# A change to a kernel

A Trainium2 kernel in Tile. Each change is traced through the code before it is run; then its result is given, and at the end why.

## The inputs

From the reference program:

~~~python
D_MODEL = 1024
BATCH = 1
SEQ = 1024
DEPTH = 1
DEC_BATCH = 1
DEC_SEQ = 32
PAST_LEN = 512
CHUNK = 64
H_A = 4
DK_A = 128
DV_A = 256
GATE_RANK = 16
GATE_TAU = 16.0
H_B = 8
HD_B = 64
BAND_CHUNKS = 8
REL_CLIP = 128
D_FF = 2816
CONV_W = 3
PLE_DIM = 256
EPS = 1e-6
QK_A = H_A * DK_A
V_A = H_A * DV_A
W_B = H_B * HD_B
REACH = BAND_CHUNKS * CHUNK
IN_SIZES = (QK_A, QK_A, V_A, V_A, GATE_RANK, W_B, W_B, W_B, D_MODEL, D_MODEL)
N_IN = sum(IN_SIZES)
kernel_name = 'hybrid_gla_chunkband_stream_step'
_drawn_inputs = setup_inputs
def setup_inputs(seed: int = 0) -> dict:
    key = jax.random.key(seed)
    ks = iter(jax.random.split(key, 32))
    nrm = lambda shape, scale: scale * jax.random.normal(next(ks), shape, jnp.float32)
    gain = lambda shape: 1.0 + nrm(shape, 0.01)
    lc = min(REACH, PAST_LEN)
    return {
        'x_prompt': nrm((BATCH, SEQ, D_MODEL), 1.0),
        'x_sample': nrm((DEC_BATCH, DEC_SEQ, D_MODEL), 1.0),
        'cache_attn_k': nrm((DEPTH, DEC_BATCH, lc, H_B, HD_B), 1.0),
        'cache_attn_v': nrm((DEPTH, DEC_BATCH, lc, H_B, HD_B), 1.0),
        'state_gla': nrm((DEPTH, DEC_BATCH, H_A, DK_A, DV_A), 1.0),
        'state_conv': nrm((DEPTH, DEC_BATCH, CONV_W - 1, D_FF), 1.0),
        'p_prompt': nrm((DEPTH, BATCH, SEQ, PLE_DIM), 1.0),
        'p_sample': nrm((DEPTH, DEC_BATCH, DEC_SEQ, PLE_DIM), 1.0),
        'g_pre_mix': gain((DEPTH, D_MODEL)),
        'w_in': nrm((DEPTH, D_MODEL, N_IN), D_MODEL ** -0.5),
        'w_a2': nrm((DEPTH, GATE_RANK, QK_A), GATE_RANK ** -0.5),
        'b_a2': nrm((DEPTH, QK_A), 0.1),
        'g_gla': gain((DEPTH, V_A)),
        'rel_bias': nrm((DEPTH, H_B, 2 * REL_CLIP + 1), 0.1),
        'w_br_a': nrm((DEPTH, V_A, D_MODEL), V_A ** -0.5),
        'w_br_b': nrm((DEPTH, W_B, D_MODEL), W_B ** -0.5),
        'w_out': nrm((DEPTH, D_MODEL, D_MODEL), D_MODEL ** -0.5),
        'g_post_mix': gain((DEPTH, D_MODEL)),
        'g_pre_ffn': gain((DEPTH, D_MODEL)),
        'w_up': nrm((DEPTH, D_MODEL, 2 * D_FF), D_MODEL ** -0.5),
        'conv_w': nrm((DEPTH, CONV_W, D_FF), CONV_W ** -0.5),
        'conv_b': nrm((DEPTH, D_FF), 0.02),
        'w_down': nrm((DEPTH, D_FF, D_MODEL), D_FF ** -0.5),
        'g_post_ffn': gain((DEPTH, D_MODEL)),
        'g_pre_ple': gain((DEPTH, D_MODEL)),
        'w_ple_gate': nrm((DEPTH, D_MODEL, D_MODEL), D_MODEL ** -0.5),
        'w_ple': nrm((DEPTH, PLE_DIM, D_MODEL), PLE_DIM ** -0.5),
        'g_post_ple': gain((DEPTH, D_MODEL)),
    }
def setup_inputs(seed=0):
    import zlib
    import numpy as np
    out = dict(_drawn_inputs(seed))
    spreads = {}
    factors = {'g_pre_mix': 3.649,
     'g_gla': 36.903,
     'rel_bias': 19.592,
     'g_post_mix': 35.787,
     'g_pre_ffn': 32.343,
     'conv_b': 21.021,
     'g_post_ffn': 196.482,
     'g_pre_ple': 193.336,
     'g_post_ple': 200.0,
     'cache_attn_k': 8.0,
     'cache_attn_v': 8.0,
     'state_conv': 4.205}
    for name, (base, spread) in spreads.items():
        noise = np.random.default_rng([zlib.crc32(name.encode()), seed]).standard_normal(out[name].shape)
        drawn = base * np.exp(spread * noise) if base else spread * noise
        out[name] = __import__('jax').numpy.asarray(drawn.astype(out[name].dtype))
    for name, factor in factors.items():
        out[name] = (out[name] * factor).astype(out[name].dtype)
    return out
~~~

## The kernel

This version passes the check below. Parts that the changes do not touch are left out, as marked.

~~~python
import contextlib
import numpy as np
import concourse.bass as bass
import concourse.bacc as bacc
import concourse.tile as tile
from concourse import mybir
from concourse.bass_utils import run_bass_kernel_spmd
from concourse.masks import make_identity
F32 = mybir.dt.float32
F32R = mybir.dt.float32r
U8 = mybir.dt.uint8
AF = mybir.ActivationFunctionType
ALU = mybir.AluOpType
P = 128
D = 1024
KT = 8
NP = 1024
NS = 32
T = NP + NS
# ... lines 20 to 23 left out
FT = 22
# ... lines 25 to 36 left out
EVB = 5
# ... lines 38 to 84 left out
UP_PLAIN = 4
WS_ENG = (0, 0, 0, 0)
# ... lines 87 to 93 left out
def emit(tc, a):
    nc = tc.nc
    ve, ac, po, pe, dma = nc.vector, nc.scalar, nc.gpsimd, nc.tensor, nc.sync
    uid = [0]
    E3 = (ve, ac, po)
# ... lines 99 to 101 left out
    def pool(name, bufs=1, side="left"):
        return tc.alloc_tile_pool(name=name, bufs=bufs, side=side, reuse_waits="tile")
    def tl(p, shape, dt=F32, tag=None, bufs=None):
        tag = tag or nm("t")
        kw = {} if bufs is None else {"bufs": bufs}
        return p.tile(list(shape), dt, name=nm(tag), tag=tag, **kw)
    psum = tc.alloc_tile_pool(name="psum", bufs=1, space=bass.MemoryType.PSUM, reuse_waits="tile")
    banks = list(PS_BAND)
    dram = tc.alloc_tile_pool(name="dram", bufs=1, space=bass.MemoryType.DRAM)
# ... lines 111 to 114 left out
    def repsum(spec):
        nonlocal psum
        psum.release()
        psum = tc.alloc_tile_pool(name=nm("psum"), bufs=1, space=bass.MemoryType.PSUM, reuse_waits="tile")
        banks[:] = spec
    def ps_mm():
        return tl(psum, [P, 512], tag="mm", bufs=banks[0])
    def ps_two():
        return tl(psum, [P, 2, 512], tag="two", bufs=banks[2])
    def ps_one():
        return tl(psum, [P, 512], tag="one", bufs=banks[1])
    cst = pool("cst")
    wp = pool("wp")
    ev = pool("ev")
    def evt():
        return tl(ev, [P, T], tag="ev", bufs=EVB)
    vec = tl(cst, [P, N_VEC], tag="vec")
    onesM = tl(cst, [P, P], tag="onesM")
    po.memset(onesM, 1.0 / D)
    onesH = tl(cst, [P, P], tag="onesH")
    po.memset(onesH, 1.0 / 256)
    ones = {}
    for key, t in (("D", onesM), ("H", onesH)):
        ones[key] = tl(cst, [P, P], F32R, tag="ones" + key + "r")
        ac.activation(ones[key], t, AF.Copy)
# ... lines 140 to 146 left out
    def rstd(s, rows=P):
        c, a = next((c, a) for c, (a, b) in enumerate(CHUNKS) if a <= s.start and s.stop <= b)
# ... lines 149 to 153 left out
    def raw_weight(dt=F32):
        return tl(wp, [P, 2, T // 2], dt, tag="raw", bufs=2).rearrange("p j t -> p (j t)")[:, : KT * P].rearrange("p (k c) -> p k c", c=P)
    def weights(src, eng=po, parts=1):
        raw = raw_weight()
        n = KT // parts
        for i in range(0, KT, n):
            dma.dma_start(raw[:, i : i + n], src[:, i : i + n])
        n = min(n, KT // 2)
        hi, lo = [], []
        with tc.high_priority():
            for i in range(0, KT, n):
                if i % (KT // 2) == 0:
                    hi.append(tl(wp, [P, KT // 2, P], F32R, tag="whi", bufs=4))
                    lo.append(tl(wp, [P, KT // 2, P], F32R, tag="wlo", bufs=4))
                b, d = slice(i, i + n), slice(i % 4, i % 4 + n)
                ac.activation(hi[-1][:, d], raw[:, b], AF.Copy)
                eng.tensor_tensor(lo[-1][:, d], raw[:, b], hi[-1][:, d], op=ALU.subtract)
        return hi, lo
    def passes(src, count, eng):
        kept = {}
        order = list(range(count))
        while True:
            for i, n in enumerate(order):
# ... lines 177 to 179 left out
                for m in order[: max(0, i - 1)]:
                    kept.pop(m, None)
            order = order[-2:] + order[-3::-1]
    def product(ps, hi, lo, blocks, xh, xl, first=True, last=True):
        n = len(blocks)
        for i, (b, kt) in enumerate(blocks):
            h, l = hi[b // 4][:, b % 4], lo[b // 4][:, b % 4]
# ... lines 187 to 189 left out
    def split_hi_lo(hi, lo, src):
        ac.activation(hi, src, AF.Copy)
        ve.tensor_tensor(lo, src, hi, op=ALU.subtract)
    def log_exp():
        tc.keep_in_program_order(ac.preload_act_table_set("natural_log_exp_and_others"))
    def inv_rms(out, acc, sel, tmp, nb=2, more=(), split=False):
        n = acc.shape[-1]
        ps = ps_one()[:, :n]
# ... lines 198 to 205 left out
        else:
            for i, t in enumerate((acc, *more)):
# ... lines 208 to 211 left out
        ac.activation(y0, y0, AF.Exp, scale=-0.5)
        ve.tensor_tensor(t, y0, y0, op=ALU.mult)
        ve.scalar_tensor_tensor(t, t, -0.5, ps, op0=ALU.mult, op1=ALU.mult)
        ve.scalar_tensor_tensor(out, t, 1.5, y0, op0=ALU.add, op1=ALU.mult)
    def sum_squares(acc, i, src, eps_term, tmp, add=ve):
# ... lines 217 to 226 left out
    d_pl = tl(dram, [8, P, T], tag="d_pl")
# ... lines 228 to 251 left out
    for n in range(KT):
        hi, lo = wple[n // 4]
        z = evt()
        for c in range(NC):
            s = chunk(c)
            ps = ps_mm()[:, : s.stop - s.start]
            product(ps, hi, lo, [(2 * (n % 4) + k, k) for k in range(2)], lambda k: ph[:, k, s], lambda k: pl[:, k, s])
# ... lines 259 to 266 left out
    for kt in range(KT):
# ... lines 268 to 271 left out
        if kt % 2:
            po.tensor_tensor(q, x, x, op=ALU.mult)
# ... lines 274 to 277 left out
        elif kt > 1:
            ve.tensor_tensor(accx, accx, x, op=ALU.add)
    import contextlib
    def hpri(f):
        return tc.high_priority() if f else contextlib.nullcontext()
    log_exp()
    for c in range(NC):
        s = chunk(c)
        inv_rms(rstd(s), accx[:, s], "D", st, split=NS_START)
    st.release()
    pp.release()
    HT, HC, HK = T // 2, T // 4, KT // 2
    FH = FT // 2
    wd = a["w_down"]
    d_s = tl(dram, [4, KT // 2, P, FH, P], tag="d_s")
    PIECES = ((0, 4), (4, 8), (8, FH))
    def down_sums():
        def step(d, src, j):
            if src[0] == "sum":
                x = d_s[src[1], j]
# ... lines 298 to 306 stand in the diff
            for d, src in group:
                for j in range(KT // 2):
                    step(d, src, j)
                    yield
            have.update(d for d, src in group)
    sums_left = down_sums()
    def project(n, evac):
        next(sums_left, None)
        hi, lo = weights(a["w_in"][n])
        for c in range(NC):
            s = chunk(c)
            ps = ps_mm()[:, : s.stop - s.start]
            product(ps, hi, lo, [(k, k) for k in range(KT)], lambda k: xh[:, k, s], lambda k: xl[:, k, s])
            with tc.high_priority():
                evac(ps, s)
    def to_tile(t):
        return lambda ps, s: ve.tensor_tensor(t[:, s], ps, rstd(s), op=ALU.mult)
    ap = pool("ap")
    d_alr = tl(dram, [80, T], F32R, tag="d_alr")
    alr = evt()[:16]
# ... lines 327 to 334 left out
        ps = ps_mm()[:48, : s.stop - s.start]
# ... lines 336 to 341 left out
    ast = tl(ev, [P, T], F32R, tag="ev", bufs=EVB)[:80]
    po.memset(ast.bitcast(F32), 0.0)
# ... lines 344 to 346 left out
    po.dma_start(d_alr, ast)
    ap.release()
    d_ob = tl(dram, [4, P, T], tag="d_ob")
    bp = pool("bp")
    def band_project(hp):
        split = [[tl(bp, [P, w], F32R, tag=f"{x}{hd}") for x, w in (("qs", T), ("kh", T + 512), ("kl", T + 512))] for hd in range(2)]
        kf, qf, vf = evt(), evt(), evt()
# ... lines 354 to 374 left out
        ps = ps_one()
# ... lines 376 to 381 left out
    def band_head(hp, hd, qf, kf, kc, split, vs, ob, sums):
# ... lines 383 to 387 left out
        for part, src in ((slice(0, T), kf), (slice(T, T + 512), kc)):
            ac.activation(kh[r, part], src[r], AF.Copy)
            E3[KLL].tensor_tensor(kl[r, part], src[r], kh[r, part], op=ALU.subtract)
# ... lines 391 to 397 left out
        po.memset(bias[64:128, NS : NS + 64], NEG)
        po.memset(bias[0:64, NS + 576 : NS + 640], NEG)
        def probs(q0, nq, k0, w, b0):
# ... lines 401 to 415 left out
            with hp_if(HPF & 4):
                ac.activation(s, s, AF.Exp, scale=-1.0, bias=sm[:nq], accum_out=sums[:nq, q0 // P : q0 // P + 1])
            return s
        def transposed(parts, nq, out):
            tp = ps_one()
            for i, (s, k0, n) in enumerate(parts):
# ... lines 422 to 431 left out
        def pair(t):
# ... lines 433 to 449 left out
            def third():
# ... lines 451 to 454 left out
                for i, (k, j0, j1) in enumerate(work):
# ... lines 456 to 479 left out
    d_ga = tl(dram, [8, P, T], tag="d_ga")
    d_gb = tl(dram, [8, P, T], tag="d_gb")
    todo_gates = [(n, w, d) for n in range(8) for w, d in ((GA0, d_ga), (GB0, d_gb))]
    def gates(cnt):
        for n, w0, dst in todo_gates[:cnt]:
            g = evt()
            project(w0 + n, to_tile(g))
            ac.activation(g, g, AF.Sigmoid)
            dma.dma_start(dst[n], g)
        del todo_gates[:cnt]
    d_inv = tl(dram, [4, 2, 9 * P], tag="d_inv")
    for hp in range(4):
        qf, kf, kc, split, vs = band_project(hp)
        ob = evt()
        if PSL and hp == 3:
            repsum(PSL)
        sums = [tl(bp, [P, 9], tag="sums", bufs=2) for hd in range(2)]
        work = []
        for hd in range(2):
            po.memset(sums[hd], 1.0)
            work += band_head(hp, hd, qf, kf, kc, split[hd], vs, ob, sums[hd])
# ... lines 501 to 507 left out
        ps = ps_one()
        for hd in range(2):
            ve.reciprocal(sums[hd], sums[hd])
            pe.transpose(ps[:9, hd * P : hd * P + P], sums[hd], ident)
# ... lines 512 to 514 left out
        if NORM == 1:
            rb = evt()
# ... lines 517 to 524 left out
    d_oa = tl(dram, [8, P, T], tag="d_oa")
    d_sr = tl(dram, [8, P, T], tag="d_sr")
# ... lines 527 to 529 left out
    def constants():
# ... lines 531 to 533 left out
        for l in range(7):
            m = 1 << l
            mf = tl(gp, [P, 64], tag="mf", bufs=2)
            po.memset(mf, 1.0)
            v = mf.rearrange("p (n m) -> p n m", m=m)
            pat = [[-2 * m, 64 // m], [0, m]]
            po.affine_select(out=v, in_=v, pattern=pat, compare_op=ALU.is_ge, fill=0.0, base=0, channel_multiplier=1)
            pat = [[2 * m, 64 // m], [0, m]]
            po.affine_select(out=v, in_=v, pattern=pat, compare_op=ALU.is_ge, fill=0.0, base=m - 1, channel_multiplier=-1)
# ... lines 543 to 545 left out
        for i in range(2):
            scores.append(tl(gp, [P, P], tag=f"scores{i}"))
            po.memset(scores[i], 0.0)
        scores_s = tl(gp, [NS, NS], tag="scores_s")
        po.memset(scores_s, 0.0)
# ... lines 551 to 553 left out
    def gla_project(h):
# ... lines 555 to 558 left out
        for part in (ORD0 if h == 0 else ORD):
            if part == "q":
                project(Q0 + h, lambda ps, s: ve.scalar_tensor_tensor(q[:, s], ps, float(P ** -0.5), rstd(s), op0=ALU.mult, op1=ALU.mult))
            elif part == "k":
                project(K0 + h, to_tile(k))
            elif part == "r":
                gla_rest(h)
            elif part == "v":
                vf.append(evt())
# ... lines 568 to 579 left out
    def gla_rest(h):
        for j in range(2):
            r = evt()
# ... lines 583 to 585 left out
    def gla_head(h, q, k, vt):
        nonlocal wa2
        b = tl(gp, [P, T], tag="b", bufs=B_BUFS)
        ua, ub, alr = evt(), evt(), tl(ev, [P, T], F32R, tag="ev", bufs=EVB)[:80]
        if wa2 is None:
            wa2 = tl(gp, [80, 512], F32R, tag="wa2")
            raw = tl(gp, [80, 512], tag="wa2f")
            po.memset(raw, 0.0)
            for i in range(0, 80, 32):
                dma.dma_start(raw[i : i + 16], a["w_a2"])
            ac.activation(wa2, raw, AF.Copy)
            ve.tensor_tensor(wa2[64:80], raw[64:80], wa2[64:80], op=ALU.subtract)
        po.dma_start(alr, d_alr)
# ... lines 599 to 604 left out
        ac.activation(ua, ua, AF.Exp, scale=-1.0)
        ac.activation(ua, ua, AF.Ln, bias=1.0)
# ... lines 607 to 614 left out
        ac.activation(qo, qo, AF.Exp, scale=1.0 / TAU)
# ... lines 616 to 711 left out
    for kt in range(4):
        t = evt()
        dma.dma_start(t, d_ob[kt])
        if NORM == 2:
            rb = evt()
# ... lines 717 to 720 left out
    d_tb = tl(dram, [8, P, T], tag="d_tb")
    for n2 in range(4):
        hi, lo = weights(a["w_br_b"][n2])
        for i in range(2):
            n = 2 * n2 + i
            g = evt()
            dma.dma_start(g, d_gb[n])
            for c in range(NC):
                s = chunk(c)
                ps = ps_mm()[:, : s.stop - s.start]
                product(ps, hi, lo, [(4 * i + k, k) for k in range(4)], lambda k: bh[:, k, s], lambda k: bl[:, k, s])
                ve.tensor_tensor(g[:, s], ps, g[:, s], op=ALU.mult)
            dma.dma_start(d_tb[n], g)
    bo.release()
    gp.release()
    psum.release()
    psum = tc.alloc_tile_pool(name="psum_wide", bufs=1, space=bass.MemoryType.PSUM, reuse_waits="tile")
    banks[:] = [MODE, 8 - MODE, 0]
    op = pool("op")
    oa = [[tl(op, [P, T], F32R, tag=f"oa{kt}{x}") for x in "hl"] for kt in range(KT)]
    for kt in range(KT):
        t = evt()
        for c in ((None,) if kt < 6 else range(NC)):
# ... lines 744 to 749 stand in the diff
    for n in range(KT):
        hi, lo = weights(a["w_br_a"][n])
        g, t = evt(), evt()
        dma.dma_start(g, d_ga[n])
        dma.dma_start(t, d_tb[n])
        for c in range(NC):
            s = chunk(c)
            ps = ps_mm()[:, : s.stop - s.start]
            product(ps, hi, lo, [(k, k) for k in range(KT)], lambda k: oa[k][0][:, s], lambda k: oa[k][1][:, s])
# ... lines 759 to 764 stand in the diff
    d_hn = tl(dram, [8, P, T], tag="d_hn")
    hh, hl = mh, ml
    zp = pool("zp", side="right")
    wo = pool("wo", side="right")
    def split_into(p, src, n, eng=ve):
        raw = raw_weight()
        dma.dma_start(raw, src)
        hi, lo = [], []
        for b in (slice(0, KT // 2), slice(KT // 2, KT)):
            hi.append(tl(p, [P, KT // 2, P], F32R, tag="ahi", bufs=n))
            lo.append(tl(p, [P, KT // 2, P], F32R, tag="alo", bufs=n))
            ac.activation(hi[-1], raw[:, b], AF.Copy)
            eng.tensor_tensor(lo[-1], raw[:, b], hi[-1], op=ALU.subtract)
        return hi, lo
    def pairs(t):
        return [t[:, k : k + 2] for k in range(0, KT, 2)]
    def newton(out, ps, tmp):
        y, t = [tl(tmp, [P, CW], tag=n, bufs=1) for n in ("y0", "y1")]
        ac.activation(y, ps, AF.Ln)
        ac.activation(y, y, AF.Exp, scale=-0.5)
        ve.tensor_tensor(t, y, y, op=ALU.mult)
        ve.scalar_tensor_tensor(t, t, -0.5, ps, op0=ALU.mult, op1=ALU.mult)
        ve.scalar_tensor_tensor(out, t, 1.5, y, op0=ALU.add, op1=ALU.mult)
# ... lines 788 to 804 left out
    def norm_steps(tmp, c, z, acc, g, resid, keep, g_next, dst, spill=None):
# ... lines 806 to 837 left out
        for i in range(KT // 2):
# ... lines 839 to 844 left out
            po.dma_start(both(keep, i), zs[i])
# ... lines 846 to 856 left out
        for i in range(KT // 2):
            times(i, g_next, rstd(s))
            if spill is not None:
                po.dma_start(both(spill, i), zs[i])
# ... lines 861 to 882 left out
    for c in range(NC):
# ... lines 884 to 886 left out
        for n in range(KT):
            hi, lo = wout[n]
            ps = ps_mm()
            product(ps[:, :CW], hi, lo, [(k, k) for k in range(KT)], lambda k: mh[:, k, s], lambda k: ml[:, k, s])
# ... lines 891 to 902 left out
    one, two = slice(0, HT), slice(HT, T)
    d_b = tl(dram, [8 * FH, P, HT], tag="d_b")
# ... lines 905 to 907 left out
    def up_buffers(f):
        gx = tl(fp, [P, GW], tag="gx", bufs=3)
        av = tl(fp, [P, T], tag="av", bufs=3)
        po.memset(gx[:, 0:2], 0.0)
        po.tensor_copy(gx[:, NP + 2 : NP + 4], convst[:, f])
        return gx, av
    def activate(f, gx, av):
# ... lines 915 to 920 left out
        po.tensor_copy(convo[:, f, 0:2], gx[:, NP : NP + 2])
        po.tensor_copy(convo[:, f, 2:4], gx[:, GW - 2 : GW])
# ... lines 923 to 926 left out
        for d, x in ((B11, one), (B12, two)) if f % 2 == 0 else ((B21, one), (B22, two)):
            po.dma_start(d[i], av[:, x])
    def row_sums(i, tile):
        x, y = tile(), tile()
        for t, k, d in ((x, 0, B12), (x, 1, B11), (y, 0, B22), (y, 1, B21)):
            po.dma_start(t[:, k], d[i])
        yield
        for o, p, q, op, d in ((x[:, 1], x[:, 1], x[:, 0], ALU.subtract, T1), (x[:, 0], x[:, 0], y[:, 0], ALU.subtract, T3),
                               (y[:, 0], y[:, 0], x[:, 1], ALU.add, T2), (y[:, 1], y[:, 1], y[:, 0], ALU.subtract, T4)):
            ve.tensor_tensor(o, p, q, op=op)
            po.dma_start(d[i], o)
            yield
    def hn_tile():
        return tl(sp, [P, 2, HT], tag="hn", bufs=2)
    def plain_out(gx, av, j, s, ps):
        if j:
            ac.activation(av[:, s], ps, AF.Copy)
        elif s.stop <= NP:
# ... lines 945 to 949 left out
    def up_one(f):
        gx, av = up_buffers(f)
        for j in range(2):
            hi, lo = weights(a["w_up"][f + FT * (1 - j)], ve)
            for c in range(NC):
                s = chunk(c)
                ps = ps_mm()[:, : s.stop - s.start]
                product(ps, hi, lo, [(k, k) for k in range(KT)], lambda k: hh[:, k, s], lambda k: hl[:, k, s])
                plain_out(gx, av, j, s, ps)
        return gx, av
    def up_plain():
        bufs = {}
        steps = [(f, j, c) for cs in ((0, 1), (2,)) for f in range(3) for j in range(2) for c in cs]
        for i, (f, j, c) in enumerate(steps):
# ... lines 964 to 968 left out
            hi, lo = wup[f, j]
            product(ps, hi, lo, [(k, k) for k in range(KT)], lambda k: hh[:, k, s], lambda k: hl[:, k, s])
            if i < 9:
                norm_part(UP_STEPS[i])
            elif i >= 11:
# ... lines 974 to 982 left out
    def quarter_rows(k):
# ... lines 984 to 986 left out
        return b[0][:, one], b[0][:, two], b[1][:, one], b[1][:, two]
# ... lines 988 to 990 left out
        ve.tensor_tensor(l, t, h, op=ALU.subtract)
    def quarter_sums():
        for n in ("t1", "t2"):
            XS[n] = [tl(sp, [P, HK, HT], F32R, tag=n + x) for x in "hl"]
        for k in range(HK):
            b11, b12, b21, b22 = quarter_rows(k)
            t1, t2 = [tl(sp, [P, HT], tag="xs", bufs=2) for i in range(2)]
            ve.tensor_tensor(t1, b12, b11, op=ALU.subtract)
            ve.tensor_tensor(t2, b22, t1, op=ALU.subtract)
            quarter_split("t1", k, t1)
# ... lines 1001 to 1009 left out
    def quarter_last():
        XS["b11"] = [t[:, up1, one] for t in (hh, hl)]
        XS["b21"] = [t[:, up2, one] for t in (hh, hl)]
        XS["b22"] = [t[:, up2, two] for t in (hh, hl)]
        XS["t4"] = [t[:, up1, two] for t in (hh, hl)]
# ... lines 1015 to 1022 left out
    def up_strassen(f, ahead=None):
        raw = [raw_weight(), raw_weight() if f == UP_PLAIN else tl(sw, [P, KT, P], tag="sraw", bufs=2)]
        for r, n in zip(raw, (f, FT + f)):
            dma.dma_start(r, a["w_up"][n])
        a11, a12, a21, a22 = raw[0][:, up1], raw[0][:, up2], raw[1][:, up1], raw[1][:, up2]
# ... lines 1028 to 1040 left out
        def mul(ps, w, n, first, last):
            x = XS[n]
            for j in range(2):
                s = slice(j * HC, (j + 1) * HC)
                for k in range(HK):
                    st, sp_ = first and k == 0, last and k == HK - 1
                    pe.matmul(ps[:, j, :HC], w[0][:, k], x[0][:, k, s], start=st, stop=False, skip_group_check=True)
                    pe.matmul(ps[:, j, :HC], w[0][:, k], x[1][:, k, s], start=False, stop=False, skip_group_check=True)
                    pe.matmul(ps[:, j, :HC], w[1][:, k], x[0][:, k, s], start=False, stop=sp_, skip_group_check=True)
            muls[0] += 1
            if f in ROW_JOBS and muls[0] > 2:
                next(ROW_JOBS[f], None)
# ... lines 1053 to 1057 left out
        c11, c12, c21 = v2(av[:, one]), v2(av[:, two]), v2(gx[:, 2 : 2 + HT])
# ... lines 1059 to 1065 left out
        if f == FT - 1:
            W = {"a11": weight(a11, 0), "a22": weight(a22, 0)}
            s1 = plus(a21, a22, ALU.add, 0)
            s2 = plus(s1, a11, ALU.subtract, 0)
            X, Y, Z, V, U = [ps_pair() for i in range(5)]
            X_, Y_, Z_, V_, U_ = [t[:, :, :HC] for t in (X, Y, Z, V, U)]
            mul(X, W["a11"], "b11", True, True)
            W["s4"] = weight(plus(a12, s2, ALU.subtract, 0), 0)
            ac.activation(p1, X_, AF.Copy)
            mul(Y, W["a22"], "t4", True, True)
            W["a12"] = weight(a12, 0)
            ac.activation(c21, Y_, AF.Copy)
            mul(Z, W["s4"], "b22", True, True)
            W["s2"] = weight(s2, 0)
            ac.activation(c12, Z_, AF.Copy)
            ahead(3)
            mul(X, W["a12"], "b21", False, True)
            W["s1"] = weight(s1, 0)
            ac.activation(c11, X_, AF.Copy)
            ahead(4)
            mul(V, W["s2"], "t2", True, True)
# ... lines 1087 to 1097 stand in the diff
                last_quarter(q, U)
            return gx, av, rest
        X = ps_pair()
        X_ = X[:, :, :HC]
        mul(X, weight(a11, WL_ENG[0]), "b11", True, True)
        ac.activation(p1, X_, AF.Copy)
        s1 = plus(a21, a22, ALU.add, WS_ENG[0])
        s2 = plus(s1, a11, ALU.subtract, WS_ENG[1])
        Y = ps_pair()
        Y_ = Y[:, :, :HC]
        mul(Y, weight(s2, WL_ENG[1]), "t2", True, True)
        ve.tensor_tensor(c12, p1, Y_, op=ALU.add)
        Z = ps_pair()
        Z_ = Z[:, :, :HC]
        mul(Z, weight(s1, WL_ENG[2]), "t1", True, True)
        ve.tensor_tensor(q, p1, Z_, op=ALU.add)
        mul(X, weight(a12, WL_ENG[3]), "b21", False, True)
        ac.activation(c11, X_, AF.Copy)
        s3 = plus(a11, a21, ALU.subtract, WS_ENG[2])
        mul(Y, weight(s3, WL_ENG[4]), "t3", False, True)
        last_quarter(q, Y)
        s4 = plus(a12, s2, ALU.subtract, WS_ENG[3])
        mul(Z, weight(s4, WL_ENG[5]), "b22", False, True)
        ve.tensor_tensor(c12, c12, Z_, op=ALU.add)
        mul(Y, weight(a22, WL_ENG[6]), "t4", False, True)
        ve.tensor_tensor(c21, p1, Y_, op=ALU.add)
        activate(f, gx, av)
    def ps_pair():
        return tl(psum, [P, 2, 512], tag="two", bufs=banks[2])
# ... lines 1127 to 1152 left out
    def load_entry(e, tile=None):
        n = min(2, 7 * FH - 2 * e)
        raws[e] = (tile or raw_tile)(), n
        po.dma_start(raws[e][0][:, :n], d_b[2 * e : 2 * e + n].rearrange("k p t -> p k t"))
# ... lines 1157 to 1161 left out
    def split_entry(e):
        raw, n = raws.pop(e)
        dst = ents[e] = entry()
        ac.activation(dst[0][:, :n], raw[:, :n], AF.Copy)
        ve.tensor_tensor(dst[1][:, :n], raw[:, :n], dst[0][:, :n], op=ALU.subtract)
    def split_weights(u, eng=ve):
        raw = raws.pop(("w", u))
        pool_, h_, l_, nb = (wp, "whi", "wlo", 4) if u % 2 == 0 else (up, "dhi", "dlo", 3)
        got = []
        for r, (k0, k1) in zip(raw, PIECES):
            m = k1 - k0
            h, l = [tl(pool_, [P, KT // 2, P], F32R, tag=t, bufs=nb)[:, :m] for t in (h_, l_)]
            ac.activation(h, r, AF.Copy)
            eng.tensor_tensor(l, r, h, op=ALU.subtract)
            got += [(h[:, k], l[:, k]) for k in range(m)]
        units[u] = got
    order = tc.manual_schedule(engines={mybir.EngineType.PE, mybir.EngineType.DVE, mybir.EngineType.Activation})
    order.__enter__()
    def first_rows():
        w0 = source(*UNITS[0])
        first = [raw_weight(), raw_weight()]
# ... lines 1183 to 1196 stand in the diff
        load_entry(e, hn_tile)
    last_up = up_strassen(FT - 1, ahead)
    order.__exit__(None, None, None)
    psum.release()
    psum = tc.alloc_tile_pool(name="psum_down", bufs=1, space=bass.MemoryType.PSUM, reuse_waits="tile")
    sw.release()
    sp.release()
    up = pool("up", side="right")
    more = tl(up, [P, 2, 2, HT], F32R, tag="u", bufs=1)
    def load_weights(u):
        raw = tl(up, [P, FH, P], tag="draw", bufs=2)
        dma.dma_start(raw, source(*UNITS[u]))
        raws["w", u] = [raw[:, k0:k1] for k0, k1 in PIECES]
    spare = [[tl(up, [P, KT // 2, P], F32R, tag=t, bufs=3) for t in ("dhi", "dlo")]]
    load_weights(1)
    spare += [tl(up, [P, HT], tag="y0", bufs=1)]
    def raw_tile():
        return tl(up, [P, 2, HT], tag="uraw", bufs=3)
    def acc_tile():
        return tl(np_, [P, 2, HT], tag="acc", bufs=2)
    def rs_tile():
        return tl(np_, [P, HT], tag="rs", bufs=2)
    def y_tiles(dt=F32):
        return [tl(p, [P, HT], dt, tag=t, bufs=1) for p, t in ((up, "y0"), (np_, "y1"))]
# ... lines 1221 to 1227 stand in the diff
        q, j = UNITS[u]
        fresh = q in (0, 2, 3, 5) or (q == 6 and j == 3)
        if fresh:
            flow[j] = chain(j)
        ps = flow[j]
        got = units.pop(u)
        for k in range(FH):
            r = FH * q + k
            xh, xl = [t[:, r % 2] for t in ents[r // 2]]
            h, l = got[k]
            for c in range(2):
                o, s = ps[:, c, :HC], slice(c * HC, (c + 1) * HC)
# ... lines 1240 to 1247 stand in the diff
    def evac(u):
        q, j = UNITS[u]
        v = raws.pop(("ps", u))[:, :, :HC]
        n1, n2 = 2 * j, 2 * j + 1
        if q == 0:
            ac.activation(z4(n1, two), v, AF.Copy)
        elif q == 1:
            ac.activation(z4(n1, one), v, AF.Copy)
        elif q == 2:
            ve.tensor_tensor(z4(n1, two), z4(n1, two), v, op=ALU.subtract)
        elif q in (3, 4):
            ve.tensor_tensor(z4(n2, two if q == 3 else one), v, z4(n1, two), op=ALU.subtract)
        elif q == 5:
            ve.tensor_tensor(z4(n2, two), z4(n2, two), v, op=ALU.subtract)
            if j == 3:
                ve.tensor_tensor(z4(n1, two), z4(n1, two), v, op=ALU.add)
        else:
            ve.tensor_tensor(z4(n1, two), z4(n1, two), v, op=ALU.add)
    waiting = {}
    def square(acc, i, src, sq=None):
# ... lines 1268 to 1275 left out
    def settle(acc):
        if id(acc) in waiting:
            i, sq = waiting.pop(id(acc))
# ... lines 1279 to 1290 left out
    def sum_mm(hl_):
        ps = chain(3)
        n = hl_[0].shape[-1]
        for c in range(n // HC):
            for i, t in enumerate(hl_):
# ... lines 1296 to 1304 left out
        ac.activation(y, y, AF.Exp, scale=-0.5)
        ve.tensor_tensor(t, y, y, op=ALU.mult)
        ve.scalar_tensor_tensor(t, t, -0.5, ps, op0=ALU.mult, op1=ALU.mult)
        ve.scalar_tensor_tensor(o, t, 1.5, y, op0=ALU.add, op1=ALU.mult)
        return out
    def rows2(d, i, s):
        return d[2 * i : 2 * i + 2, :, s].rearrange("k p t -> p k t")
    def residual(i, s):
        r = res_tile()[:, :, : s.stop - s.start]
        dma.dma_start(r, rows2(d_x1, i, s))
        return r
    def scaled(i, s, g, rs):
        for n in (2 * i, 2 * i + 1):
            ve.scalar_tensor_tensor(z[:, n, s], z[:, n, s], col(g + n), rs, op0=ALU.mult, op1=ALU.mult)
        return z[:, 2 * i : 2 * i + 2, s]
    def joined(i, s, rs, res):
        zz = scaled(i, s, G_POST_FFN, rs)
        ve.tensor_tensor(zz, zz, res, op=ALU.add)
        po.dma_start(rows2(a["y"], i, s), zz)
        return zz
    def operand(i, s, rs, dst):
        zz = scaled(i, s, G_PRE_PLE, rs)
        ac.activation(dst[0], zz, AF.Copy)
# ... lines 1328 to 1343 stand in the diff
        down_slots.setdefault(u, []).append((f, x))
    need = [-(-FH * (q + 1) // 2) for q in range(7)]
    for q in range(6):
        new = list(range(need[q], need[q + 1]))
        early, late = new[:3], new[3:]
        for v in range(4):
            u = 4 * q + v
            mine = [early[v]] if v < 3 else late
            for e in mine:
                if v < 3:
                    at(u, split_entry, e)
                else:
                    at(u, split_entry, e)
    fetch = [None] + [e for u in range(24) for f, x in down_slots.get(u, ()) for e in x]
    def n_total(key, acc):
        kv[key] = total(kv[acc])
    def n_sum(key):
        kv[key] = sum_mm(kv[key])
    def n_inv(key):
        kv[key] = inverse(kv[key])
    def h_square(key, i, s, sq=True):
        if i == 0:
            kv[key] = acc_tile()[:, :, : s.stop - s.start]
        square(kv[key], i, z[:, 2 * i : 2 * i + 2, s])
    def n_load(key, i, s):
        kv[key, "res", i] = residual(i, s)
    def n_join(key, i, s, sq=True):
        joined(i, s, kv[key], kv.pop((key, "res", i)))
    def n_oper(key, i, s, es, c):
        if c == 0:
            es.append(entry())
        w = s.stop - s.start
        operand(i, s, kv[key], [t[:, :, c : c + w] for t in es[i]])
    for j in range(4):
        at(17 + j, h_square, "a1", j, one)
# ... lines 1379 to 1406 stand in the diff
    activate(FT - 1, *last_up[:2])
    dma.dma_start(a["o_conv"], convo)
    fp.release()
    np_ = pool("np")
    z = tl(np_, [P, KT, T], tag="z", bufs=1)
    last_rows = row_sums(FH - 1, res_tile)
    nxt = 9
# ... lines 1414 to 1424 stand in the diff
        for f, x in down_slots.get(u, ()):
            f(*x)
            if f is split_entry and nxt < need[6]:
                load_entry(nxt)
                nxt += 1
    GLOADS = (*range(KT), 4, 3, 2, 5, 0, 1, 6, 7)
    plan = [("one", n) for n in range(KT)]
    plan += [("g3", n) for n in (5, 6, 7, 4, 3, 2)] + [("g4", n) for n in (4, 3, 2, 5)]
    plan += [("g3", 0), ("g4", 0), ("g3", 1), ("g4", 1), ("g4", 6), ("g4", 7)]
    wgate, users = {}, {}
    held, used = {}, []
    last_use = []
    for g, (_, n) in enumerate(plan):
        if n not in held or held[n] < len(last_use) - 3:
            held[n] = len(last_use)
            assert GLOADS[held[n]] == n
            last_use.append(g)
        users[g] = held[n]
        last_use[held[n]] = g
    gnext = [0]
    def gate_weights():
# ... lines 1446 to 1450 left out
        for b in (slice(0, KT // 2), slice(KT // 2, KT)):
            h, l = [tl(pool_, [P, KT // 2, P], F32R, tag=t, bufs=nb) for t in (h_, l_)]
            dma.dma_start(h.bitcast(F32), d_g[n, 0, :, b])
            dma.dma_start(l.bitcast(F32), d_g[n, 1, :, b])
# ... lines 1455 to 1458 left out
    def gate_tile(ps, n, es, c0, w, mid=None):
        got = wgate[users[n]]
        for k in range(KT):
            h, l = got[k]
            xh, xl = [t[:, k % 2] for t in es[k // 2]]
            for c in range(w // HC):
                o, s = ps[:, c, :HC], slice(c0 + c * HC, c0 + (c + 1) * HC)
# ... lines 1466 to 1468 left out
            if mid and k == 2:
                mid()
    def g_begin(key, i, s):
        w = s.stop - s.start
        t = raw_tile()[:, :, :w]
        dma.dma_start(t, rows2(d_pl, i, s))
        kv[key, i] = t
    def sig_tile(w):
        n = kv["sigs"] = kv.get("sigs", -1) + 1
        t = tl(up, [P, FH, P], tag="draw", bufs=2).rearrange("p k c -> p (k c)")[:, : 2 * HT].rearrange("p (k t) -> p k t", k=2) if n % 4 < 2 else tl(wp, [P, 2, HT], tag="raw", bufs=2)
        return t[:, :, :w]
    def g_sig1(n):
        i = n // 2
        if n % 2 == 0:
            kv["s1", i] = sig_tile(HT)
        sg = kv["s1", i][:, n % 2].rearrange("p (j c) -> p j c", c=HC)
        ac.activation(sg, kv.pop(("ps", "one", n))[:, :, :HC], AF.Sigmoid)
    def g_mult(key, i, s, sg):
        t = kv.pop((key, i))
        zz = z[:, 2 * i : 2 * i + 2, s]
        ve.tensor_tensor(zz, t, sg, op=ALU.mult)
        n = kv[key, "n"] = kv.get((key, "n"), -1) + 1
        if n == 0:
            kv[key] = acc_tile()[:, :, : s.stop - s.start]
# ... lines 1493 to 1505 stand in the diff
    def half(key, i, s, c):
        joined(i, s, kv[key][:, c : c + HC], kv.pop((key, "res", i, c)))
    def half_load(key, i, s, c):
        kv[key, "res", i, c] = residual(i, s)
    def gains(i, s):
        for n in (2 * i, 2 * i + 1):
            ac.activation(z[:, n, s], z[:, n, s], AF.Copy, scale=col(G_POST_PLE + n))
    def y_load(i):
        kv["y", i] = res_tile()[:, :, :HC]
        dma.dma_start(kv["y", i], rows2(a["y"], i, four))
    on(0, evac, 27)
    on(0, h_square, "a3", 3, two)
    on(0, n_total, "r3", "a3")
    mids[1] = n_sum, "r3"
    on(0, half_load, "r3", 0, three, 0)
    on(0, half_load, "r3", 1, three, 0)
    for n in range(KT):
        on(n + 1, g_sig1, n)
    on(1, n_inv, "r3")
    for i in range(4):
        on(2 + i // 2, half, "r3", i, three, 0)
        on(2 + i // 2, half_load, "r3", (i + 2) % 4, three if i < 2 else four, 0 if i < 2 else HC)
        on(2 + i // 2, h_square, "a4", i, three)
    on(3, n_total, "r4", "a4")
    on(4, half, "r3", 0, four, HC)
    on(4, half_load, "r3", 2, four, HC)
    mids[4] = n_sum, "r4"
    on(4, n_inv, "r4")
    on(4, h_square, "a6", 0, four)
    for i in range(4):
        on(5, n_oper, "r4", i, three, E2, 0)
    for i in range(1, 4):
        on(6, half, "r3", i, four, HC)
        if i == 1:
# ... lines 1540 to 1573 stand in the diff
    on(20, final, "f1", 3, one)
    on(20, gains, 2, four)
# ... lines 1576 to 1586 stand in the diff
    def g_single(n):
        zz = z[:, n, four]
        sg = kv["s7"][:, n % 2]
        ac.activation(sg, kv["ps", "g4", 3][:, n % 2, :HC], AF.Sigmoid)
        ve.tensor_tensor(zz, kv["g4", 3][:, n % 2], sg, op=ALU.mult)
        ve.tensor_tensor(sg, zz, zz, op=ALU.mult)
    for g, (part, n) in enumerate(plan):
# ... lines 1594 to 1604 stand in the diff
        for f, x in sched.get(g, ()):
            f(*x)
    kv["s7"] = sig_tile(HC)
    g_single(6)
    ac.activation(z[:, 6, four], z[:, 6, four], AF.Copy, scale=col(G_POST_PLE + 6))
    acc = kv["g4"]
# ... lines 1611 to 1624 stand in the diff
        ve.tensor_tensor(zz, zz, rs.unsqueeze(1).to_broadcast([P, 2, HC]), op=ALU.mult)
        if i < 2:
            po.dma_start(rows2(a["y"], i, four), zz, accum_op=ALU.add)
        else:
            ve.tensor_tensor(zz, zz, kv["y", i], op=ALU.add)
            dma.dma_start(rows2(a["y"], i, four), zz)
    order.__exit__(None, None, None)
    np_.release()
    up.release()
    mp.release()
    wp.release()
    cst.release()
    dram.release()
    psum.release()
def _slabs(w, cols):
    k = w.shape[0]
    out = np.stack([w[:, c : c + P].reshape(k // P, P, P).transpose(1, 0, 2) for c in cols])
    return np.ascontiguousarray(out)
def _packed(s, per):
    n, p, k, c = s.shape
    return np.ascontiguousarray(s.reshape(n // per, per, p, k, c).transpose(0, 2, 1, 3, 4).reshape(n // per, p, per * k, c))
def _tiles(v):
    return v.reshape(-1, P).T
def kernel(**inputs):
# ... lines 1649 to 1664 left out
    arr["w_ple_gate"] = _slabs(i["w_ple_gate"][0], tiles8)
# ... lines 1666 to 1676 left out
    at = np.concatenate([np.arange(512, 512 + NS), np.arange(640)])
    at = np.clip(512 + np.arange(P)[:, None] - at[None, :], -128, 128) + 128
    arr["rel"] = np.ascontiguousarray(i["rel_bias"][0][:, at])
# ... lines 1680 to 1706 left out
~~~

## The check

Each version is built for the chip and then run in the instruction-level simulator with its race detector on. The run must end, and the outputs must be finite and agree with the reference within bounds. A version can fail by a data race, a semaphore race, a deadlock, NaN or inf, wrong values, a read of memory that it has not written, or a refusal by the build. The simulator fills memory that was never written with NaN and refuses most reads of bytes that still belong to an earlier tile. Tile gives a tile its slot at its first write; tiles of one tag take their slots in the order in which the code first writes them, while other ready work may be reordered; a deadlock over slots is found when the kernel is built.

## Change 1, to the kernel above

~~~diff
--- before.py
+++ after.py
@@ -298,9 +298,9 @@
             else:
                 x = wd[2 * j + src[1], :, src[2]]
             if d in have:
-                po.dma_start(d_s[d, j], x, accum_op=ALU.add)
+                tc.keep_in_program_order(po.dma_start(d_s[d, j], x, accum_op=ALU.add))
             else:
-                dma.dma_start(d_s[d, j], x)
+                tc.keep_in_program_order(dma.dma_start(d_s[d, j], x))
         have = set()
         for group in (((0, ("w", 0, 0)), (1, ("w", 1, 0))), ((0, ("w", 1, 0)), (1, ("w", 1, 1))), ((2, ("sum", 0)),),
                       ((2, ("w", 1, 1)),), ((3, ("sum", 2)),), ((3, ("w", 0, 1)),)):
@@ -744,6 +744,15 @@
             s = slice(0, T) if c is None else chunk(c)
             dma.dma_start(t[:, s], d_oa[kt, :, s])
             split_hi_lo(oa[kt][0][:, s], oa[kt][1][:, s], t[:, s])
+    d_g = tl(dram, [KT, 2, P, KT, P], tag="d_g")
+    def presplit(n):
+        raw, hi = evt(), tl(ev, [P, T], F32R, tag="ev", bufs=EVB)
+        raw, hi = raw[:, : KT * P], hi[:, : KT * P]
+        dma.dma_start(raw.rearrange("p (k c) -> p k c", c=P), a["w_ple_gate"][n])
+        ac.activation(hi, raw, AF.Copy)
+        ve.tensor_tensor(raw.bitcast(F32R), raw, hi, op=ALU.subtract)
+        dma.dma_start(d_g[n, 0].rearrange("p k c -> p (k c)"), hi.bitcast(F32))
+        dma.dma_start(d_g[n, 1].rearrange("p k c -> p (k c)"), raw)
     mp = pool("mp", side="right")
     mh = tl(mp, [P, KT, T], F32R, tag="mh")
     ml = tl(mp, [P, KT, T], F32R, tag="ml")
@@ -759,6 +768,7 @@
             ve.tensor_tensor(g[:, s], ps, g[:, s], op=ALU.mult)
             ve.tensor_tensor(g[:, s], g[:, s], t[:, s], op=ALU.add)
             split_hi_lo(mh[:, n, s], ml[:, n, s], g[:, s])
+        presplit(n)
     op.release()
     ev.release()
     d_x1 = tl(dram, [8, P, T], tag="d_x1")
@@ -1087,11 +1097,11 @@
             W["s3"] = weight(plus(a11, a21, ALU.subtract, 0), 0)
             ve.tensor_tensor(q, p1, V_, op=ALU.add)
             ve.tensor_tensor(c12, c12, q, op=ALU.add)
+            mul(U, W["s1"], "t1", True, True)
             ahead(5)
-            mul(U, W["s1"], "t1", True, True)
-            ahead(6)
             ve.tensor_tensor(c12, c12, U_, op=ALU.add)
             mul(V, W["s3"], "t3", False, True)
+            ahead(6)
             def rest():
                 ve.tensor_tensor(q, p1, V_, op=ALU.add)
                 ve.tensor_tensor(c21, c21, q, op=ALU.add)
@@ -1183,14 +1193,17 @@
         dma.dma_start(first[0], w0[:, :KT])
         dma.dma_start(first[1][:, : FH - KT], w0[:, KT:])
         raws["w", 0] = first[0][:, :4], first[0][:, 4:8], first[1][:, : FH - KT]
-        split_weights(0)
     def ahead(m):
         if m == 3:
             first_rows()
-        if m > 2:
+        if m < 5:
             split_entry(m - 3)
-        if m < 5:
             load_entry(m - 1, hn_tile)
+        elif m == 5:
+            split_entry(2)
+        else:
+            split_weights(0)
+            split_entry(3)
     def source(q, j):
         return (wd[2 * j, :, 0], wd[2 * j, :, 1], d_s[2, j], d_s[0, j], wd[2 * j + 1, :, 1], d_s[1, j], d_s[3, j])[q]
     for e in range(2):
@@ -1221,7 +1234,8 @@
     def res_tile():
         return tl(np_, [P, 2, HT], tag="pr0", bufs=2)
     def chain(j):
-        return tl(psum, [P, 2, 512], tag="two" if j < 3 else "aux", bufs=3 if j < 3 else 1)
+        return tl(psum, [P, 2, 512], tag=("c0", "c1", "c2", "aux")[j], bufs=1)
+    places = [chain(j) for j in (3, 2, 0, 1)]
     def mm(ps, w, x, st, sp_):
         pe.matmul(ps, w, x, start=st, stop=sp_, skip_group_check=True)
     def down_unit(u, mid=None):
@@ -1240,8 +1254,8 @@
                 mm(o, h, xh[:, s], fresh and k == 0, False)
                 mm(o, h, xl[:, s], False, False)
                 mm(o, l, xh[:, s], False, k == FH - 1)
-            if mid and k == 3:
-                mid()
+            if mid and k == mid[0]:
+                mid[1]()
         raws["ps", u] = ps
     def z4(n, s):
         return z[:, n, s].rearrange("p (j c) -> p j c", c=HC)
@@ -1328,16 +1342,6 @@
         ve.tensor_tensor(dst[1], zz, dst[0], op=ALU.subtract)
     three, four = slice(HT, HT + HC), slice(HT + HC, T)
     E1, E2 = [], []
-    d_g = tl(dram, [KT, 2, P, KT, P], tag="d_g")
-    def presplit(n):
-        raw = raw_weight()
-        dma.dma_start(raw, a["w_ple_gate"][n])
-        hi = raw_weight(F32R)
-        ac.activation(hi, raw, AF.Copy)
-        lo = raw.bitcast(F32R)
-        ve.tensor_tensor(lo, raw, hi, op=ALU.subtract)
-        dma.dma_start(d_g[n, 0], hi.bitcast(F32))
-        dma.dma_start(d_g[n, 1], raw)
     kv = {}
     down_slots = {}
     def at(u, f, *x):
@@ -1379,28 +1383,26 @@
     at(20, n_total, "r1", "a1")
     at(21, n_inv, "r1")
     for i in range(4):
-        at(19 + i if i < 2 else 20 + i, n_load, "r1", i, one)
-    for i, u in enumerate((22, 22, 23, 23)):
+        at(19 + i if i < 2 else 19 + i, n_load, "r1", i, one)
+    for i, u in enumerate((21, 22, 22, 23)):
         at(u, n_join, "r1", i, one)
         at(u, h_square, "a2", i, one)
-    at(23, n_total, "r2", "a2")
-    at(24, n_inv, "r2")
-    for i, u in enumerate((25, 26, 26, 27)):
+    at(24, n_total, "r2", "a2")
+    at(25, n_inv, "r2")
+    for i, u in enumerate((26, 26, 26, 27)):
         at(u, n_oper, "r2", i, one, E1, 0)
     for j in range(3):
         at(25 + j, h_square, "a3", j, two)
-    for n in range(KT):
-        at(2 + 2 * n, presplit, n)
-    MID = {21: lambda: n_sum("r1"), 24: lambda: n_sum("r2")}
+    MID = {21: (0, lambda: n_sum("r1")), 25: (3, lambda: n_sum("r2"))}
     for e in range(4, 7):
         load_entry(e)
     order = tc.manual_schedule(engines={mybir.EngineType.PE, mybir.EngineType.DVE, mybir.EngineType.Activation})
     order.__enter__()
     split_entry(4)
     load_entry(7)
-    last_up[2]()
     split_entry(5)
     load_entry(8)
+    last_up[2]()
     slots.append((more[:, :, 0], more[:, :, 1]))
     down_unit(0)
     split_weights(1)
@@ -1414,11 +1416,12 @@
     for u in range(len(UNITS)):
         if u:
             down_unit(u, MID.get(u))
-            evac(u - 1)
         if u + 2 < len(UNITS):
             load_weights(u + 2)
         if 0 < u < len(UNITS) - 1:
             split_weights(u + 1, po if u + 1 >= 20 else ve)
+        if u:
+            evac(u - 1)
         if u in (1, 2):
             for i in range(1 if u == 1 else 4):
                 next(last_rows)
@@ -1493,13 +1496,17 @@
         square(kv[key], n, zz, sg)
     def g_one(i):
         g_mult("g1", i, one, kv.pop(("s1", i)))
+    def g_sig(key, i):
+        kv["s", key, i] = sig_tile(HC)
+        ac.activation(kv["s", key, i], kv.pop(("ps", key, i))[:, :, :HC], AF.Sigmoid)
     def g_pair(key, i, s):
-        sg = sig_tile(HC)
-        ac.activation(sg, kv.pop(("ps", key, i))[:, :, :HC], AF.Sigmoid)
-        g_mult(key, i, s, sg)
+        g_mult(key, i, s, kv.pop(("s", key, i)))
     def final(key, i, s):
         zz = scaled(i, s, G_POST_PLE, kv[key])
         po.dma_start(rows2(a["y"], i, s), zz, accum_op=ALU.add)
+    def gate_sums():
+        kv["sums"] = kv.get("sums", -1) + 1
+        return chain(kv["sums"] % 3)
     sched, mids = {}, {}
     def on(g, f, *x):
         sched.setdefault(g, []).append((f, x))
@@ -1540,34 +1547,40 @@
             on(6, half_load, "r3", 3, four, HC)
         on(6, h_square, "a6", i, four)
     on(7, n_total, "r5", "a6")
-    on(6, g_begin, "g1", 0, one)
-    on(6, g_begin, "g1", 1, one)
+    on(2, g_begin, "g1", 0, one)
+    on(5, g_one, 0)
+    on(5, g_begin, "g1", 1, one)
     mids[8] = n_sum, "r5"
     on(8, n_inv, "r5")
     for i in range(4):
         on(9 if i < 2 else 10, n_oper, "r5", i, four, E2, HC)
-    on(8, g_begin, "g1", 2, one)
-    on(10, g_one, 0)
-    on(10, g_begin, "g3", 3, three)
+    on(7, g_one, 1)
+    on(7, g_begin, "g1", 2, one)
+    on(8, g_begin, "g1", 3, one)
+    on(9, g_begin, "g3", 3, three)
+    on(10, g_sig, "g3", 3)
+    on(11, g_sig, "g3", 2)
+    on(11, g_one, 2)
+    on(11, g_begin, "g3", 2, three)
     on(11, g_pair, "g3", 3, three)
-    on(11, g_one, 1)
-    on(11, g_begin, "g3", 2, three)
-    on(12, g_pair, "g3", 2, three)
-    on(12, g_one, 2)
-    on(12, g_begin, "g1", 3, one)
+    on(12, g_one, 3)
     on(12, g_begin, "g3", 1, three)
-    on(13, g_one, 3)
+    on(13, g_sig, "g3", 1)
+    on(13, g_pair, "g3", 2, three)
+    on(13, n_total, "f1", "g1")
     on(14, g_pair, "g3", 1, three)
-    on(14, n_total, "f1", "g1")
     on(14, g_begin, "g4", 1, four)
     mids[16] = n_sum, "f1"
+    on(16, g_sig, "g4", 1)
     on(16, n_inv, "f1")
     on(16, g_begin, "g4", 2, four)
+    on(17, g_sig, "g4", 2)
+    on(17, g_pair, "g4", 1, four)
     on(17, final, "f1", 0, one)
-    on(17, g_pair, "g4", 1, four)
     on(17, g_begin, "g3", 0, three)
     on(18, final, "f1", 1, one)
     on(18, g_pair, "g4", 2, four)
+    on(20, g_sig, "g3", 0)
     on(18, g_begin, "g4", 0, four)
     on(19, final, "f1", 2, one)
     on(19, gains, 1, four)
@@ -1576,11 +1589,10 @@
     on(20, g_begin, "g4", 3, four)
     on(20, g_pair, "g3", 0, three)
     on(20, n_total, "f3", "g3")
+    on(21, g_sig, "g4", 0)
     on(21, g_pair, "g4", 0, four)
     on(21, gains, 0, four)
     on(22, n_inv, "f3")
-    on(22, final, "f3", 0, three)
-    on(22, final, "f3", 1, three)
     on(21, y_load, 2)
     on(21, y_load, 3)
     mids[22] = n_sum, "f3"
@@ -1594,11 +1606,11 @@
         mid = mids.get(g)
         call = (lambda m=mid: m[0](*m[1:])) if mid else None
         if part == "one":
-            ps = kv["ps", part, n] = tl(psum, [P, 2, 512], tag="two", bufs=3)
+            ps = kv["ps", part, n] = gate_sums()
             gate_tile(ps, g, E1, 0, HT, call)
         else:
             if ("ps", part, n // 2) not in kv:
-                kv["ps", part, n // 2] = tl(psum, [P, 2, 512], tag="two", bufs=3)
+                kv["ps", part, n // 2] = gate_sums()
             gate_tile(kv["ps", part, n // 2][:, n % 2 : n % 2 + 1], g, E2, 0 if part == "g3" else HC, HC, call)
         while gnext[0] < len(GLOADS) and last_use[gnext[0] - 3] <= g:
             gate_weights()
@@ -1611,14 +1623,15 @@
     settle(acc)
     ve.tensor_tensor(acc[:, 0], acc[:, 0], acc[:, 1], op=ALU.add)
     ve.tensor_tensor(acc[:, 0], acc[:, 0], kv["s7"][:, 0], op=ALU.add)
-    final("f3", 2, three)
+    final("f3", 0, three)
     g_single(7)
     log_exp()
     ps = chain(3)[:, :1, :HC]
     pe.matmul(ps, onesM, acc[:, 0], start=True, stop=False)
     pe.matmul(ps, onesM, kv["s7"][:, 1], start=False, stop=True)
     ac.activation(z[:, 7, four], z[:, 7, four], AF.Copy, scale=col(G_POST_PLE + 7))
-    final("f3", 3, three)
+    for i in range(1, 4):
+        final("f3", i, three)
     rs = inverse(ps)
     for i in range(4):
         zz = z[:, 2 * i : 2 * i + 2, four]
~~~

### Trace

1. Hunks in order.
- `step`: both `d_s` DMAs are wrapped in `tc.keep_in_program_order`.
- `d_g` and `presplit` move up. They now use two "ev" tiles (EVB = 5), and `presplit(n)` runs in the `w_br_a` loop.
- Last Strassen unit: `mul(U, ...)` moves before `ahead(5)`, and `ahead(6)` after `mul(V, W["s3"])`.
- `ahead`: `split_weights(0)` moves from m == 3 to m == 6 (tags whi, wlo, raw).
- `chain`: tags c0, c1, c2, aux, one buffer each, plus the unwritten tiles `places`.
- `down_unit`: `mid` becomes a pair (k, function).
- r1 and r2 slots, `MID`, and the place of `last_up[2]()` change.
- `evac(u - 1)` moves after the weight load and split.
- Gates: `g_sig` is split from `g_pair`, `gate_sums` is added, and the begin, one, pair and final slots are shifted.

2. Does `keep_in_program_order` close a cycle? Each step touches only DRAM: `wd`, `d_s[src]`, `d_s[d, j]`. A "sum" source such as `("sum", 0)` is finished by an earlier group. The added edges run forward in program order, and no SBUF slot is held by these DMAs.

3. `presplit`, first trip. Ev tiles are written in the order g, t, raw, hi, then g, t of trip 1. The sixth request needs a slot freed by trip 0, such as that of g, freed by `split_hi_lo(mh..., g)`, which comes earlier in code. No cycle over five slots. Shapes: raw is [:, :1024] of 1056, viewed as p k c with c = 128, matching `w_ple_gate[n]` [128, 8, 128]; `d_g[n, 0]` flattens to 1024 contiguous elements. The subtract writes `raw.bitcast(F32R)` over its own input elementwise, at equal addresses and equal width. Both DMAs come before `ev.release()`. `gate_weights` reads `d_g[n, 0]` and `d_g[n, 1]`, all eight written here.

4. Do the Strassen PSUM tiles still fit? X is last read by `ac.activation(c11, X_)`, before the first write of U in both orders. V is accumulated again by `mul(V, W["s3"])`, after `ve.tensor_tensor(q, p1, V_)`; the tile dependency orders them. Moving `mul(U)` ahead of `ahead(5)` adds no wait on the entries.

5. Are the `first` tiles safe until m == 6? "raw" has two buffers and `raw[0]` of unit 21 holds one, so `first[1]` may wait for the last read of a11, `plus(a11, a21, ...)` for s3. The readers in `split_weights(0)` now stand after that operation, so this waits on something earlier. The three whi and three wlo tiles follow weights whose multiplications are already issued. No other raw tile is written between. Entries: before, m = 3..6 split 0..3 and m = 3, 4 loaded 2, 3; after, the same. `raws["w", 0]` is set at m = 3 and popped at m = 6.

6. `last_up[2]()` now follows `split_entry(5)`. `rest` reads p1, q, V_ and U_. Could the uraw tile of entry 5 lie over p1 or q, whose last reads now stand later in the fixed DVE order? That would be a cycle: the subtract of entry 5 waits for its DMA, the DMA for the slot, and the slot for `rest`. The pools of p1 and q are in left-out lines (1059 to 1065). This stays open on the printed lines. `rest` needs nothing from entry 5 itself, and `down_unit(0)` still follows both.

7. PSUM after the switch: four tags of two banks make eight, exactly the 8 banks of 2 KiB. `places` is never written, so it takes no slot by the first-write rule. U or V may lie under c0 to aux; the first matmul there waits for `rest`, which waits for no down unit.

8. Down units. With u = 4q + j, c_j is fresh at q = 0, 2, 3, 5. Unit 8 needs `evac(4)`, issued in trip 5. Unit 20 needs `evac(16)`, trip 17. aux: unit 19 is evacuated in trip 20, and `n_sum("r1")` comes in unit 21 after k = 0; unit 23 is evacuated in trip 24, `n_sum("r2")` is in unit 25 at k = 3, `n_inv` at 25 reads it, and unit 27 writes it after. `evac(u - 1)` still precedes the slots that read z: at u = 20, `evac(19)`, then `h_square("a1", 3)`, then `n_total`. Splitting u+1 first needs units up to u-1 only for whi or dhi slots, already issued on PE.

9. Residuals in "pr0", two buffers: loads at 19, 20, 21, 22; joins 0 at 21, 1 and 2 at 22, 3 at 23. Load 2 is coded before join 0 of slot 21, so its DMA waits; join 0 needs only load 0, and the DVE does not wait for load 2 until 22. Load 3 waits for join 1, which needs load 1. It drains. `n_inv("r1")` is appended in 21 before join 0.

10. r2: squares at 21, 22, 22, 23; total 24, sum 25, inverse 25, operands 26, 26, 26, 27. E1 is complete before gate 0. acc tiles: a3 at 25 takes a1's, freed by the r1 total.

11. `gate_sums` by hand. "one" 0..7 use c0, c1, c2, c0, c1, c2, c0, c1; `g_sig1(n)` runs at n + 1, so gate 3 finds gate 0's tile read at slot 1. Then:
- (g3,2) at gate 8 takes c2, last read at 6.
- (g3,3) at 9 takes c0, read at 7.
- (g3,1) at 12 takes c1, read at 8.
- (g4,2) at 14 takes c2, `g_sig` at 11.
- (g4,1) at 15 takes c0, `g_sig` at 10.
- (g3,0) at 18 takes c1, `g_sig` at 13.
- (g4,0) at 19 takes c2, `g_sig` at 17.
- (g4,3) at 22 takes c0, `g_sig` at 16.

Each read is issued before the reuse.

12. Is any `g_sig` before both halves exist? Pairs complete at gates 10 (g3,3), 11 (g3,2), 13 (g3,1), 16 (g4,1), 17 (g4,2), 20 (g3,0) and 21 (g4,0); the `g_sig` slots are 10, 11, 13, 16, 17, 20, 21. Each `g_pair` follows its `g_sig`, slots 20 and 21 included, by order of the `on` calls.

13. Sigmoid tiles: draw, draw, raw, raw, repeated. The tight one is number 5, (g3,2) at 11, which takes the tile of `s1,1`. Its square may be held in `waiting` until `g_one(2)`, coded after it in slot 11. The freeing add is on old data, and `g_one(2)` uses `s1,2`, filled at 5 and 6, so ACT would wait for DVE without DVE needing that sigmoid. The body of `square` is left out. Number 6 at 13 takes `s1,2`, settled at 12; 7 at 16 takes `s1,3`, settled by the total at 13; 8 and 11 find theirs last read at 11 and 17, 9 and 10 find theirs settled at 14 and 20.

14. uraw, three buffers: g1,0 at 2 is freed at 5; g1,2, g1,3 and g3,3 fill all three at 9; slot 11 frees g1,2 before `g_begin("g3", 2)`. At 20 g3,0, g4,0 and g4,3 make three. acc: g1 at 5 takes a4's, freed by the r4 total at 3 or its sum in gate 4; a6 keeps the other; g3 at 11 takes a6's; g4 at 17 takes g1's after the sum in gate 16.

15. The f3 finals move behind the loop. `kv["f3"]` is inverted at 22; the last `inverse` takes the other rs tile, f1's, last read at 20. z columns `three` are not rewritten; `gains` touches only `four`. All four finals run once.

16. Weighing: wrong values would need a missed or reordered sum, and steps 8, 11, 12 and 15 show none. The riskiest new access is the PSUM reuse in `gate_sums`, closed by `kv.pop(("ps", key, i))` in `g_sig` before each third request. The residue is step 6, a possible slot cycle at build over unseen pool placement. The forecast is a pass, with deadlock as the leading alternative.

Verdict before the run: it passes the check (chance of passing: 75 in 100).

### Result

The version passed the check. It also gave the right result on a Trainium2 chip.

## Why change 1 passed

A near version read memory that it had not written, or went out of bounds:

~~~text
RuntimeError: Attempt to read data for psum tensor c1_3074_21134 (id: 801) accessed memory that's potentially conflicting with
  - c1_3041_20907 (line 107, 
~~~

From that version to this one:

~~~diff
--- before.py
+++ after.py
@@ -1581,5 +1581,5 @@
     on(18, final, "f1", 1, one)
     on(18, g_pair, "g4", 2, four)
-    on(19, g_sig, "g3", 0)
+    on(20, g_sig, "g3", 0)
     on(18, g_begin, "g4", 0, four)
     on(19, final, "f1", 2, one)
~~~

`g_sig` takes the whole two-bank tile: `kv.pop(("ps", key, i))[:, :, :HC]`. `gate_tile` fills one half per gate, through `[:, n % 2 : n % 2 + 1]`, so a sigmoid is sound only after both halves of its pair. In `plan`, the halves of the pair ("g3", 0) are two gates apart: n = 0 is gate 18 and n = 1 is gate 20. `on(20, g_sig, "g3", 0)` runs after gate 20, and `on(20, g_pair, "g3", 0, three)` is registered later in the same slot.

The near version differs only in `on(19, g_sig, "g3", 0)`. After gate 19 the second half of that tile has no write. By `gate_sums`, ("g3", 0) is tile 13 and ("g3", 1) tile 10; both take `c1`. The unwritten bank still belongs to the earlier `c1` tile, which fits the message: a read for `c1_3074_21134` conflicts with `c1_3041_20907`. The message names no gate, so the pair is likely ("g3", 0) over ("g3", 1).

The pop would also have made gate 20 request a fresh tile, so the halves would lie apart. The deciding rule is the check's refusal of bytes of an earlier tile; the gate numbers come from the code.

The trace in hindsight. Step 12 decided it: pair ("g3", 0) completes at gate 20 and its `g_sig` stands at 20, exactly the line the near version breaks. Step 11's rotation over `c0`, `c1`, `c2` recounts correctly and gives the tag in the message. Step 16 ranked buffer reuse above half-filled pairs, though the near fault was the latter. The pass settles step 6: the later `last_up[2]()` closes no slot cycle. Steps 5, 13 and 15 rest partly on unprinted bodies (`weight`, `square`, `settle`, `inverse`), and step 4 on the unprinted value of `banks[2]`; the pass and the chip result agree with them.

To carry over. When the read of a two-half PSUM tile becomes its own scheduled call, list the gate that writes each half and check that the read's slot is no earlier than the later one, and that a `kv.pop` does not remove the tile before its second half is written.
